# A change to a kernel

A Trainium2 kernel in Tile. Each change is traced through the code before it is run; then its result is given, and at the end why.

## The inputs

From the reference program:

~~~python
D_MODEL = 2048
BATCH = 1
SEQ = 256
DEPTH = 1
N_ATT_HEADS = 8
HEAD_DIM = 128
ATT_WIDTH = N_ATT_HEADS * HEAD_DIM
MOBA_BLOCK = 256
MOBA_TOPK = 3
Q_CHUNK = 128
N_SGU_GROUPS = 8
SGU_GROUP_DIM = 128
SGU_WIDTH = N_SGU_GROUPS * SGU_GROUP_DIM
SGU_CHUNK = 128
IN_SPLITS = (ATT_WIDTH, ATT_WIDTH, ATT_WIDTH, ATT_WIDTH,
             SGU_WIDTH, SGU_WIDTH, SGU_WIDTH,
             D_MODEL, D_MODEL)
IN_WIDTH = 4 * ATT_WIDTH + 3 * SGU_WIDTH + 2 * D_MODEL
EPS = 1e-6
NEG_INF = -1e30
kernel_name = "hybrid_moba_gmlp_gated_layer"
_drawn_inputs = setup_inputs
def setup_inputs(seed: int = 0) -> dict:
    key = jax.random.key(seed)
    ks = jax.random.split(key, 12)
    f32 = jnp.float32
    x = jax.random.normal(ks[0], (BATCH, SEQ, D_MODEL), f32)
    norm_g = 1.0 + 0.02 * jax.random.normal(ks[1], (DEPTH, D_MODEL), f32)
    w_in = jax.random.normal(ks[2], (DEPTH, D_MODEL, IN_WIDTH), f32) * D_MODEL ** -0.5
    q_norm_g = 1.0 + 0.02 * jax.random.normal(ks[3], (DEPTH, HEAD_DIM), f32)
    k_norm_g = 1.0 + 0.02 * jax.random.normal(ks[4], (DEPTH, HEAD_DIM), f32)
    sgu_norm_g = 1.0 + 0.02 * jax.random.normal(ks[5], (DEPTH, SGU_GROUP_DIM), f32)
    w_spatial = jax.random.normal(ks[6], (DEPTH, N_SGU_GROUPS, SGU_CHUNK, SGU_CHUNK), f32) * SGU_CHUNK ** -0.5
    b_spatial = 1.0 + 0.1 * jax.random.normal(ks[7], (DEPTH, N_SGU_GROUPS, SGU_CHUNK), f32)
    w_proj_a = jax.random.normal(ks[8], (DEPTH, ATT_WIDTH, D_MODEL), f32) * ATT_WIDTH ** -0.5
    w_proj_b = jax.random.normal(ks[9], (DEPTH, SGU_WIDTH, D_MODEL), f32) * SGU_WIDTH ** -0.5
    w_out = jax.random.normal(ks[10], (DEPTH, D_MODEL, D_MODEL), f32) * D_MODEL ** -0.5
    return {"x": x, "norm_g": norm_g, "w_in": w_in, "q_norm_g": q_norm_g,
            "k_norm_g": k_norm_g, "sgu_norm_g": sgu_norm_g, "w_spatial": w_spatial,
            "b_spatial": b_spatial, "w_proj_a": w_proj_a, "w_proj_b": w_proj_b,
            "w_out": w_out}
def setup_inputs(seed=0):
    import zlib
    import numpy as np
    out = dict(_drawn_inputs(seed))
    spreads = {}
    factors = {'norm_g': 6.342, 'q_norm_g': 8.0, 'k_norm_g': 8.0, 'sgu_norm_g': 8.0, 'b_spatial': 2.845}
    for name, (base, spread) in spreads.items():
        noise = np.random.default_rng([zlib.crc32(name.encode()), seed]).standard_normal(out[name].shape)
        drawn = base * np.exp(spread * noise) if base else spread * noise
        out[name] = __import__('jax').numpy.asarray(drawn.astype(out[name].dtype))
    for name, factor in factors.items():
        out[name] = (out[name] * factor).astype(out[name].dtype)
    return out
~~~

## The kernel

This version passes the check below.

~~~python
from contextlib import ExitStack
import numpy as np
import concourse.bacc as bacc
import concourse.bass as bass
import concourse.tile as tile
from concourse import mybir
from concourse.bass_utils import run_bass_kernel_spmd
from concourse.masks import make_identity
from concourse._compat import with_exitstack
F32 = mybir.dt.float32
F32R = mybir.dt.float32r
BF16 = mybir.dt.bfloat16
U8 = mybir.dt.uint8
AF = mybir.ActivationFunctionType
ALU = mybir.AluOpType
AX = mybir.AxisListType
P = 128
S = 256
D = 2048
KT = D // P
H = 8
EPS = 1e-6
NEG_INF = -1e30
ATT_SCALE = P ** -0.5
WORDS = 2048
B = 512
COLS = {"q": 0, "k": 1024, "v": 2048, "za": 3072, "ub": 4096, "vb": 5120, "zb": 6144,
        "ga": 7168, "gb": 9216}
SK = (0, 1, 2, 3)
MIXED = (4, 5, 0, 1, 6, 2, 3, 7)
GATE = (5, 0, 1, 6, 2, 3, 4, 7)
OUT = ((0, 1, 4, 2, 5, 3, 6, 7), (4, 0, 1, 5, 2, 3, 6, 7))
FIRST = (0, 1, 4, 5, 6, 2, 3, 7)
FIRST_SK = (2, 3)
NVEC = KT + 2 + H
def schedule():
    s = []
    def quad(name, c, order):
        s.extend(("quad", name, c, kp, n) for n, kp in enumerate(order))
    quad("q", 0, FIRST)
    for name in ("k", "v", "za", "vb", "ub", "zb"):
        quad(name, 0, MIXED)
    for c in range(4):
        quad("g", c, GATE)
        s.extend(("proj", "proj", c, q, q) for q in range(4))
    for c in range(2):
        quad("out", c, OUT[c])
    return s
@with_exitstack
def hybrid_layer_kernel(
    ctx: ExitStack,
    tc: tile.TileContext,
    w: bass.AP,
    xT: bass.AP,
    x: bass.AP,
    wsT: bass.AP,
    sg: bass.AP,
    out: bass.AP,
):
    nc = tc.nc
    G = schedule()
    NG = len(G)
    const = ctx.enter_context(tc.tile_pool(name="const", bufs=1))
    big = ctx.enter_context(tc.tile_pool(name="big", bufs=10))
    unit = ctx.enter_context(tc.tile_pool(name="unit", bufs=10))
    wpool = ctx.enter_context(tc.tile_pool(name="wpool", bufs=6))
    small = ctx.enter_context(tc.tile_pool(name="small", bufs=4))
    psum = ctx.enter_context(tc.tile_pool(name="psum", bufs=1, space=bass.MemoryType.PSUM))
    def slot(dtype, name):
        return big.tile([P, WORDS], dtype, tag="big", name=name)
    def u(name, dtype=F32):
        return unit.tile([P, B], dtype, tag="u", name=name)
    def bank(b, name):
        return psum.tile([P, B], F32, tag=f"b{b}", name=name)
    def f(ap):
        return ap.bitcast(F32)
    raw, wh, wl, th, tl = {}, {}, {}, {}, {}
    def strassen(i):
        if i >= NG or G[i][0] != "quad":
            return False
        if G[i][1] == G[0][1]:
            return G[i][3] in FIRST_SK
        return G[i][3] in SK or (G[i][1] == "g" and G[i][3] == 4)
    def load_piece(i, a, b):
        nc.sync.dma_start(raw[i][:, a:b], w[i, :, a:b])
    def new_raw(i):
        raw[i] = wpool.tile([P, WORDS], F32, tag="raw", bufs=4, name=f"raw{i}")
    def load(i, pieces=1):
        if i >= NG:
            return
        new_raw(i)
        n = WORDS // pieces
        for a in range(pieces):
            load_piece(i, a * n, (a + 1) * n)
    def halve(h, l, r):
        nc.scalar.copy(h, r)
        nc.vector.tensor_tensor(l, r, f(h), op=ALU.subtract)
    def split(i, pieces=1, js=None):
        if i >= NG:
            return
        r = raw[i]
        if not strassen(i):
            if i not in wh:
                wh[i] = wpool.tile([P, WORDS], F32R, tag="wh", bufs=3, name=f"wh{i}")
                wl[i] = wpool.tile([P, WORDS], F32R, tag="wl", bufs=3, name=f"wl{i}")
            n = WORDS // pieces
            for j in js or range(pieces):
                sl = slice(j * n, (j + 1) * n)
                halve(wh[i][:, sl], wl[i][:, sl], r[:, sl])
            return
        t = wpool.tile([P, WORDS], F32, tag="raw", bufs=4, name=f"t{i}")
        two = t[:, 0:2 * B].rearrange("p (a n) -> p a n", a=2)
        nc.vector.tensor_tensor(two, r[:, B:3 * B].rearrange("p (a n) -> p a n", a=2),
                                r[:, None, 0:B].to_broadcast([P, 2, B]), op=ALU.add)
        nc.vector.tensor_tensor(t[:, 2 * B:3 * B], t[:, 0:B], r[:, 2 * B:3 * B], op=ALU.add)
        nc.vector.tensor_tensor(t[:, 3 * B:], t[:, 2 * B:3 * B], r[:, 3 * B:], op=ALU.add)
        wh[i] = wpool.tile([P, 3 * B], F32R, tag="whp", bufs=2, name=f"whp{i}")
        wl[i] = wpool.tile([P, 3 * B], F32R, tag="wlp", bufs=2, name=f"wlp{i}")
        th[i] = wpool.tile([P, WORDS], F32R, tag="wh", bufs=3, name=f"th{i}")
        tl[i] = wpool.tile([P, WORDS], F32R, tag="wl", bufs=3, name=f"tl{i}")
        a, b = slice(0, 2 * B), slice(2 * B, WORDS)
        nc.scalar.copy(wh[i], r[:, B:])
        for sl in (a, b):
            nc.scalar.copy(th[i][:, sl], t[:, sl])
        nc.vector.tensor_tensor(wl[i], r[:, B:], f(wh[i]), op=ALU.subtract)
        for sl in (a, b):
            nc.vector.tensor_tensor(tl[i][:, sl], t[:, sl], f(th[i][:, sl]), op=ALU.subtract)
    X = {}
    def heads(ap):
        return ap.rearrange("p (h d) -> p h d", d=P)
    xv = const.tile([P, NVEC + S], F32, name="xv")
    vec = xv[:, 0:NVEC]
    xt = [slot(F32, f"xt{i}").rearrange("p (k t) -> p k t", t=S) for i in range(2)]
    xu_h, xu_l = [], []
    def load_x(p0, p1):
        nc.sync.dma_start(xt[p0 // 8][:, p0 % 8:(p1 - 1) % 8 + 1, :],
                          xT[:, NVEC + p0 * S:NVEC + p1 * S].rearrange("p (k t) -> p k t", t=S))
    new_raw(0)
    nc.sync.dma_start(xv, xT[:, 0:NVEC + S])
    load_piece(0, 0, B)
    load_piece(0, B, 2 * B)
    load_x(1, 2)
    load_piece(0, 2 * B, WORDS)
    load_x(2, 4)
    load(1, pieces=2)
    load_x(8, 10)
    load(2, pieces=2)
    load_x(10, 12)
    load(3, pieces=2)
    load_x(12, 14)
    load_x(4, 8)
    load_x(14, 16)
    def load_nat():
        X["xn"] = [slot(F32, f"xnat{m}") for m in range(2)]
        for m in range(2):
            nc.sync.dma_start(X["xn"][m], x[m * P:(m + 1) * P, :])
    for i in range(2):
        xu_h.append(slot(F32R, f"xuh{i}").rearrange("p (k t) -> p k t", t=S))
        xu_l.append(slot(F32R, f"xul{i}").rearrange("p (k t) -> p k t", t=S))
    warm = unit.tile([P, B], BF16, tag="u", name="warm")
    nc.vector.memset(warm, 0.0)
    ps_w = bank(0, "ps_w")
    for _ in range(8):
        nc.tensor.matmul(ps_w, warm[:, 0:P], warm, start=True, stop=True)
    def split_x(kp, js=None):
        i, a = kp // 4, 2 * (kp % 4)
        for j in js or range(2):
            src = xv[:, NVEC:] if kp + j == 0 else xt[i][:, a + j, :]
            nc.scalar.activation(xt[i][:, a + j, :], src, AF.Copy, scale=vec[:, 2 * kp + j:2 * kp + j + 1])
        sl = slice(a + js[0], a + js[0] + 1) if js else slice(a, a + 2)
        src = xt[i][:, sl, :]
        nc.scalar.copy(xu_h[i][:, sl, :], src)
        nc.vector.tensor_tensor(xu_l[i][:, sl, :], src, f(xu_h[i][:, sl, :]), op=ALU.subtract)
    ident = const.tile([P, P], F32, name="ident")
    make_identity(nc, ident)
    mhalf = const.tile([P, 8], F32, name="mhalf")
    nc.gpsimd.memset(mhalf, -0.5)
    tri_f = u("tri_f").rearrange("p (h t) -> p h t", t=P)
    nc.gpsimd.memset(tri_f, 1.0)
    nc.gpsimd.affine_select(out=tri_f, in_=tri_f, pattern=[[0, 4], [-1, P]], base=0,
                            channel_multiplier=1, compare_op=ALU.is_ge, fill=0.0)
    tri = const.tile([P, 4, P], U8, name="tri")
    nc.gpsimd.tensor_copy(tri, tri_f)
    gain = const.tile([P, P], F32, name="gain")
    def load_mix():
        X["ws"] = [u(f"ws{c}") for c in range(2)]
        for c in range(2):
            t = heads(X["ws"][c])
            nc.sync.dma_start(t, wsT[:, 4 * c:4 * c + 4, :])
            nc.gpsimd.affine_select(out=t, in_=t, pattern=[[0, 4], [1, P]], base=0,
                                    channel_multiplier=-1, compare_op=ALU.is_ge, fill=0.0)
        nc.sync.dma_start(gain, bass.AP(tensor=sg.tensor, offset=sg.offset, ap=[[0, P], [1, P]]))
    rstd = const.tile([P, 2], F32, name="rstd")
    ssum = const.tile([P, 2], F32, name="ssum")
    def rsqrt(dst, src, n, count):
        ms = small.tile([P, 8], F32, tag="ms", name="ms")
        nc.vector.tensor_scalar(ms[:, :n], src, 1.0 / count, EPS, op0=ALU.mult, op1=ALU.add)
        nc.gpsimd.tensor_tensor(dst, ms[:, :n], mhalf[:, :n], op=ALU.pow)
    def stats():
        for m in range(2):
            t = X["xn"][m]
            nc.scalar.activation(t, t, AF.Square, accum_out=ssum[:, m:m + 1])
        rsqrt(rstd, ssum, 2, D)
    def spare(t):
        return t.rearrange("p (k h) t -> p k h t", h=2)[:, :, 0, P:]
    def forms_4():
        Fs = u("F4").rearrange("p (a k t) -> p a k t", a=4, t=P)
        four_forms(Fs, xt[1][:, 0:2, :])
        X["F4"] = Fs[:, :, 0]
    def halves_4():
        nc.scalar.copy(spare(xu_h[0]), X["F4"])
        nc.vector.tensor_tensor(spare(xu_l[0]), X["F4"], f(spare(xu_h[0])), op=ALU.subtract)
    def forms(src, name):
        Fs = slot(F32, f"F{name}").rearrange("p (a k t) -> p a k t", a=4, t=P)
        four_forms(Fs, src)
        X["F", name] = Fs
    def four_forms(Fs, src):
        X4 = src.rearrange("p (k h) t -> p k h t", h=2)
        a11, a12, a21, a22 = X4[:, :, 0, 0:P], X4[:, :, 1, 0:P], X4[:, :, 0, P:], X4[:, :, 1, P:]
        F = [Fs[:, a] for a in range(4)]
        nc.vector.tensor_tensor(F[0], a22, a21, op=ALU.subtract)
        nc.vector.scalar_tensor_tensor(F[1], F[0], -1.0, a11, op0=ALU.mult, op1=ALU.subtract)
        nc.vector.tensor_tensor(F[2], a11, a21, op=ALU.subtract)
        nc.vector.tensor_tensor(F[3], a12, F[1], op=ALU.add)
    def halves_f(name):
        Fh = X["Fh", name] = slot(F32R, f"Fh{name}").rearrange("p (a k t) -> p a k t", a=4, t=P)
        Fl = X["Fl", name] = slot(F32R, f"Fl{name}").rearrange("p (a k t) -> p a k t", a=4, t=P)
        nc.scalar.copy(Fh, X["F", name])
        nc.vector.tensor_tensor(Fl, X["F", name], f(Fh), op=ALU.subtract)
    def three(acc, hi, lo, bh, bl, start, stop, first=False):
        order = ((lo, bh), (hi, bh), (hi, bl))
        if first:
            order = ((hi, bh), (lo, bh), (hi, bl))
        for n, (a, b) in enumerate(order):
            nc.tensor.matmul(acc, a, b, start=(start and n == 0), stop=(stop and n == 2))
    BLK = {"12": 0, "11": 1, "22": 2, "21": 3}
    def direct(L, hs, ls, i, kp, start, stop):
        t, a = kp // 4, 2 * (kp % 4)
        order = [(c, kh) for c in range(4) for kh in range(2)]
        if i == 0:
            order = [(c, kh) for kh in range(2) for col in (1, 0) for c in (col, 2 + col)]
        for c, kh in order:
            r, col = c // 2, c % 2
            hi = hs[t][:, a + kh, r * P:(r + 1) * P]
            lo = ls[t][:, a + kh, r * P:(r + 1) * P]
            o = BLK[f"{kh + 1}{col + 1}"] * B
            three(L[c], hi, lo, wh[i][:, o:o + B], wl[i][:, o:o + B], start[c == 3] and kh == 0, stop and kh == 1,
                  first=(i == 0))
    def seven(E, L, i, kp, first, last, started, hs, ls, Fh, Fl):
        a = 2 * (kp % 4)
        def A(kh, r):
            return hs[kp // 4][:, a + kh, r * P:(r + 1) * P], ls[kp // 4][:, a + kh, r * P:(r + 1) * P]
        def Fm(n):
            if kp == 4:
                return spare(hs[0])[:, n], spare(ls[0])[:, n]
            return Fh[:, n, kp, :], Fl[:, n, kp, :]
        def W(b):
            o = (BLK[b] - 1) * B
            return wh[i][:, o:o + B], wl[i][:, o:o + B]
        def T(n):
            return th[i][:, n * B:(n + 1) * B], tl[i][:, n * B:(n + 1) * B]
        for acc, (hi, lo), (bh, bl) in ((L[0], A(1, 0), W("21")), (L[1], Fm(3), W("22")), (E[0], A(0, 0), W("11")),
                                       (E[3], Fm(0), T(0)), (E[2], Fm(2), T(1)), (E[1], Fm(1), T(2)),
                                       (L[2], A(1, 1), T(3))):
            three(acc, hi, lo, bh, bl, first if any(acc is e for e in E) else not started, last and any(acc is e for e in E))
    def early(E, name, res=None):
        c11, h, c22, c12 = (u(f"{name}_{n}") for n in ("c11", "h", "c22", "c12"))
        nc.scalar.copy(c11, E[0])
        nc.vector.tensor_tensor(h, E[1], c11, op=ALU.add)
        nc.vector.tensor_tensor(c12, E[3], h, op=ALU.add)
        nc.vector.tensor_tensor(h, E[2], h, op=ALU.add)
        nc.vector.tensor_tensor(c22, E[3], h, op=ALU.add)
        if res:
            for t, r, op in ((c11, res[0], ALU.add), (c12, res[1], ALU.subtract), (h, res[2], ALU.add),
                             (c22, res[3], ALU.subtract)):
                nc.vector.tensor_tensor(t, t, r, op=op)
        return c11, c12, h, c22
    def final_one(L, e, j, sl=slice(0, B)):
        nc.vector.tensor_tensor(e[j][:, sl], L[j][:, sl], e[j][:, sl], op=ALU.subtract if j % 2 else ALU.add)
    def final(L, e):
        for j in range(4):
            final_one(L, e, j)
        c11, c12, h, c22 = e
        return [[c11, c12], [h, c22]]
    def sums(C, name):
        r = [1.0, 1.0] if name == "vb" else [rstd[:, m:m + 1] for m in range(2)]
        for m in range(2):
            for c in range(2):
                ss = small.tile([P, 4], F32, tag="ss", bufs=8, name="ss")
                junk = u("junk")
                for h in range(4):
                    sl = slice(h * P, (h + 1) * P)
                    nc.scalar.activation(junk[:, sl], C[m][c][:, sl], AF.Square, scale=r[m],
                                         accum_out=ss[:, h:h + 1])
                rs = small.tile([P, 4], F32, tag="rs", bufs=8, name="rs")
                rsqrt(rs, ss, 4, P)
                if name != "vb":
                    nc.gpsimd.tensor_scalar(rs, rs, r[m], None, op0=ALU.mult)
                X["rs", name, m, c] = rs
    def norm_qk(name):
        C = X[name]
        for m in range(2):
            for c in range(2):
                for h in range(4):
                    sl = C[m][c][:, h * P:(h + 1) * P]
                    nc.scalar.activation(sl, sl, AF.Copy, scale=X["rs", name, m, c][:, h:h + 1])
    def norm_v():
        C = X["vb"]
        for m in range(2):
            for c in range(2):
                for h in range(4):
                    sl = C[m][c][:, h * P:(h + 1) * P]
                    nc.scalar.activation(sl, sl, AF.Copy, scale=X["rs", "vb", m, c][:, h:h + 1])
                t = heads(C[m][c])
                nc.vector.tensor_tensor(t, t, gain[:, None, :].to_broadcast([P, 4, P]), op=ALU.mult)
    def func(name, fn):
        for m in range(2):
            for c in range(2):
                nc.scalar.activation(X[name][m][c], X[name][m][c], fn, scale=rstd[:, m:m + 1])
    def transpose4(b, src, name):
        ps = bank(b, name)
        for h in range(4):
            nc.tensor.transpose(ps[:, h * P:(h + 1) * P], src[:, h * P:(h + 1) * P], ident)
        return ps.rearrange("p (h t) -> p h t", t=P)
    def turn_qk(name, banks):
        dst = X[name + "T"] = slot(F32, name + "T").rearrange("p (h t) -> p h t", t=S)
        col = KT + (0 if name == "q" else 1)
        for n, (m, c) in enumerate(((0, 0), (1, 0), (0, 1), (1, 1))):
            ps = transpose4(banks[n], X[name][m][c], f"ps_{name}T{m}{c}")
            nc.scalar.activation(dst[:, 4 * c:4 * c + 4, m * P:(m + 1) * P], ps, AF.Copy, scale=vec[:, col:col + 1])
    def score(banks):
        X["S1"] = slot(F32, "S1").rearrange("p (h t) -> p h t", t=S)
        for hg in range(2):
            X["S0", hg] = u(f"S0{hg}").rearrange("p (h t) -> p h t", t=P)
            nc.gpsimd.memset(X["S0", hg], NEG_INF)
        nc.gpsimd.memset(X["S1"][:, :, P:], NEG_INF)
        qT, kT = X["qT"], X["kT"]
        n = 0
        for hg in range(2):
            for c, b in ((0, 0), (1, 0), (1, 1)):
                ps = bank(banks[n % 4], f"ps_s{c}{hg}{b}")
                n += 1
                for h in range(4):
                    nc.tensor.matmul(ps[:, h * P:(h + 1) * P], qT[:, 4 * hg + h, c * P:(c + 1) * P],
                                     kT[:, 4 * hg + h, b * P:(b + 1) * P], start=True, stop=True)
                pv = ps.rearrange("p (h t) -> p h t", t=P)
                dst = X["S0", hg] if c == 0 else X["S1"][:, 4 * hg:4 * hg + 4, b * P:(b + 1) * P]
                if b < c:
                    nc.scalar.copy(dst, pv)
                else:
                    nc.vector.copy_predicated(dst, tri, pv)
    def softmax(hg):
        for c in range(2):
            s = X["S0", hg] if c == 0 else X["S1"][:, 4 * hg:4 * hg + 4, :]
            mx = small.tile([P, 4], F32, tag="mx", name="mx")
            nc.vector.reduce_max(mx, s, axis=AX.X)
            nm = small.tile([P, 4], F32, tag="nm", name="nm")
            nc.vector.tensor_scalar_mul(nm, mx, -ATT_SCALE)
            sm = small.tile([P, 4], F32, tag="sm", name="sm")
            for h in range(4):
                nc.scalar.activation(s[:, h, :], s[:, h, :], AF.Exp, bias=nm[:, h:h + 1], scale=ATT_SCALE,
                                     accum_out=sm[:, h:h + 1])
            rc = X["rc", c, hg] = small.tile([P, 4], F32, tag="rc", bufs=4, name="rc")
            nc.vector.reciprocal(rc, sm)
    def turn_p(hg, banks):
        pt = X["PT", hg] = slot(F32, f"PT{hg}")[:, 0:12 * P].rearrange("p (n h t) -> p n h t", n=3, t=P)
        for n, (c, b) in enumerate(((0, 0), (1, 0), (1, 1))):
            s = X["S0", hg] if c == 0 else X["S1"][:, 4 * hg:4 * hg + 4, :]
            ps = bank(banks[n], f"ps_p{hg}{n}")
            for h in range(4):
                nc.tensor.transpose(ps[:, h * P:(h + 1) * P], s[:, h, b * P:(b + 1) * P], ident)
            nc.scalar.activation(pt[:, n], ps.rearrange("p (h t) -> p h t", t=P), AF.Copy, scale=rstd[:, b:b + 1])
    def attend(hg, banks):
        v, pt = X["v"], X["PT", hg]
        for c in range(2):
            ps = bank(banks[c], f"ps_a{hg}{c}")
            for h in range(4):
                sl = slice(h * P, (h + 1) * P)
                nc.tensor.matmul(ps[:, sl], pt[:, c, h, :], v[0][hg][:, sl], start=True, stop=(c == 0))
                if c == 1:
                    nc.tensor.matmul(ps[:, sl], pt[:, 2, h, :], v[1][hg][:, sl], start=False, stop=True)
            za = X["za"][c][hg]
            for h in range(4):
                sl = slice(h * P, (h + 1) * P)
                nc.scalar.activation(za[:, sl], za[:, sl], AF.Copy, scale=X["rc", c, hg][:, h:h + 1])
            nc.vector.tensor_tensor(za, ps, za, op=ALU.mult)
    def mix(banks):
        for c in range(2):
            for m in range(2):
                vn = X["vb"][m][c]
                ps = bank(banks[2 * c + m], f"ps_m{c}{m}")
                for j in range(4):
                    sl = slice(j * P, (j + 1) * P)
                    nc.tensor.matmul(ps[:, sl], X["ws"][c][:, sl], vn[:, sl], start=True, stop=True)
                for j in range(4):
                    sl = slice(j * P, (j + 1) * P)
                    g = KT + 2 + 4 * c + j
                    nc.scalar.activation(vn[:, sl], ps[:, sl], AF.Identity, bias=vec[:, g:g + 1])
    def spatial():
        for m in range(2):
            for c in range(2):
                nc.vector.tensor_tensor(X["ub"][m][c], X["ub"][m][c], X["vb"][m][c], op=ALU.mult)
    def gate_b():
        for m in range(2):
            for c in range(2):
                nc.vector.tensor_tensor(X["zb"][m][c], X["zb"][m][c], X["ub"][m][c], op=ALU.mult)
    def halves(dst_h, dst_l, ps):
        nc.scalar.copy(dst_h, ps)
        nc.vector.tensor_tensor(dst_l, ps, f(dst_h), op=ALU.subtract)
    def turn_z(name, banks):
        X[name + "h"] = slot(F32R, name + "h").rearrange("p (k t) -> p k t", t=S)
        X[name + "l"] = slot(F32R, name + "l").rearrange("p (k t) -> p k t", t=S)
        for n, (m, c) in enumerate(((0, 0), (1, 0), (0, 1), (1, 1))):
            ps = transpose4(banks[n % len(banks)], X[name][m][c], f"ps_{name}{m}{c}")
            d = (slice(None), slice(4 * c, 4 * c + 4), slice(m * P, (m + 1) * P))
            halves(X[name + "h"][d], X[name + "l"][d], ps)
    def turn_m(c, banks):
        i = c % 2
        for a in ("mh", "ml") + (("mf",) if i == 0 else ()):
            if (a, i) not in X:
                X[a, i] = slot(F32 if a == "mf" else F32R, f"{a}{i}").rearrange("p (k t) -> p k t", t=S)
        for m in range(2):
            ps = transpose4(banks[m % len(banks)], X["m", c][m], f"ps_mT{c}{m}")
            d = (slice(None), slice(c // 2, 8, 2), slice(m * P, (m + 1) * P))
            if i == 0:
                nc.scalar.copy(X["mf", i][d], ps)
            if i == 0 and c == 0 and m == 1:
                continue
            halves(X["mh", i][d], X["ml", i][d], ps)
    def merge(c, Y):
        g = X["g", c]
        for m in range(2):
            nc.vector.tensor_tensor(g[m][0], Y[m], g[m][0], op=ALU.mult)
        for m in range(2):
            nc.vector.tensor_tensor(g[m][1], Y[2 + m], g[m][1], op=ALU.mult)
            nc.vector.tensor_tensor(g[m][0], g[m][0], g[m][1], op=ALU.add)
        X["m", c] = [g[0][0], g[1][0]]
    def mm_rows(acc, hl, i, kts, k0, first, last, by_row=False):
        order = [(kk, m) for kk in range(4) for m in range(2)]
        if by_row:
            order = [(kk, m) for m in range(2) for kk in range(4)]
        for kk, m in order:
            hi, lo = hl(k0 + kk, m)
            three(acc[m], hi, lo, wh[i][:, kk * B:(kk + 1) * B], wl[i][:, kk * B:(kk + 1) * B],
                  first and kk == 0, last and kk == 3)
    xres = {}
    def load_res(c):
        xres[c] = [u(f"xres{c}{j}") for j in range(4)]
        for j, t in enumerate(xres[c]):
            m, o = j // 2, (2 * c + j % 2) * B
            nc.scalar.dma_start(t, x[m * P:(m + 1) * P, o:o + B])
    def post_out(c, L, e):
        for j in range(4):
            m, o = j // 2, (2 * c + j % 2) * B
            pieces = 2 if (c, j) == (1, 3) else 1
            n = B // pieces
            for a in range(pieces):
                sl = slice(a * n, (a + 1) * n)
                final_one(L, e, j, sl)
                nc.sync.dma_start(out[m * P:(m + 1) * P, o + a * n:o + (a + 1) * n], e[j][:, sl])
    first = {}
    for i, g in enumerate(G):
        first.setdefault((g[1], g[2]), i)
    later = {}
    def at(i, fn, *a):
        later.setdefault(i, []).append((fn, a))
    free = {}
    def aux(fn, *a, n0=0, n1=4):
        fn(*a, free["banks"][n0:n1])
    i0 = first["q", 0]
    at(i0 + 2, lambda: forms(xt[0], "x"))
    at(i0 + 2, halves_f, "x")
    at(i0 + 3, forms_4)
    at(i0 + 3, load_nat)
    at(i0 + 6, stats)
    at(i0 + 20, halves_4)
    i0 = first["k", 0]
    at(i0 + 1, sums, None, "q")
    at(i0 + 3, norm_qk, "q")
    i0 = first["v", 0]
    at(i0 + 0, turn_qk, "q", None)
    at(i0 + 1, sums, None, "k")
    at(i0 + 3, norm_qk, "k")
    i0 = first["za", 0]
    at(i0 + 0, turn_qk, "k", None)
    at(i0 + 1, score, None)
    at(i0 + 2, softmax, 0)
    at(i0 + 2, softmax, 1)
    i0 = first["vb", 0]
    at(i0 + 0, turn_p, 0, None)
    at(i0 + 0, turn_p, 1, None)
    at(i0 + 0, func, "za", AF.Silu)
    at(i0 + 1, attend, 0, None)
    at(i0 + 1, attend, 1, None)
    at(i0 + 3, load_mix)
    i0 = first["ub", 0]
    at(i0 + 0, turn_z, "za", None)
    at(i0 + 1, func, "vb", AF.Gelu_apprx_tanh)
    at(i0 + 2, sums, None, "vb")
    at(i0 + 4, norm_v)
    i0 = first["zb", 0]
    at(i0 + 0, mix, None)
    at(i0 + 1, func, "ub", AF.Gelu_apprx_tanh)
    at(i0 + 2, spatial)
    i0 = first["g", 0]
    at(i0 + 1, func, "zb", AF.Silu)
    at(i0 + 2, gate_b)
    at(first["proj", 0] + 0, turn_z, "zb", "late")
    at(first["proj", 3] + 1, turn_m, 0, "L01")
    at(first["proj", 3] + 1, turn_m, 2, "L23")
    at(first["proj", 3] + 2, lambda: forms(X["mf", 0], "m"))
    at(first["proj", 3] + 2, halves_f, "m")
    at(first["proj", 3] + 2, turn_m, 1, "L01")
    at(first["out", 0] + 0, turn_m, 3, "L3")
    at(first["out", 0] + 0, load_res, 0)
    at(first["out", 1] - 1, load_res, 1)
    ordered = ExitStack()
    ordered.enter_context(tc.manual_schedule(engines={mybir.EngineType.Activation, mybir.EngineType.DVE}))
    split_x(0, [0])
    split(0, 4, [0])
    split(0, 4, [1])
    split_x(0, [1])
    split(0, 4, [2])
    split(0, 4, [3])
    split_x(FIRST[1])
    split(1, 4)
    split_x(FIRST[2])
    def fac(name):
        if name == "out":
            return [X.get(("mh", i)) for i in range(2)], [X.get(("ml", i)) for i in range(2)]
        return xu_h, xu_l
    def direct22(i):
        return any(not strassen(j) for j in range(i - G[i][4], i))
    E, L = [0, 2, 4, 3], [1, 5, 6, 7]
    e = None
    for i, (kind, name, c, kp, n) in enumerate(G):
        if i == 8:
            ordered.close()
        if i:
            load(i + 3)
        split(i + 2, 2 if i < 2 else 1)
        for pair in {0: FIRST[3:4], 1: FIRST[4:7], 3: FIRST[7:]}.get(i, ()):
            split_x(pair)
        if kind == "quad":
            if n == 0:
                if i and G[i - 1][0] == "quad":
                    E, L = L, E
                Lt = [bank(b, f"acc_{name}{c}_{j}") for j, b in enumerate(L[:3])]
                Et = None
            if len(Lt) == 3 and not strassen(i):
                Lt.append(bank(L[3], f"acc_{name}{c}_3"))
            if strassen(i) and Et is None:
                Et = [bank(b, f"seven_{name}{c}_{j}") for j, b in enumerate(E)]
            if strassen(i):
                sk = FIRST_SK if i < 8 else SK
                last = 4 if name == "g" else sk[-1]
                f8 = "m" if name == "out" else "x"
                seven(Et, Lt, i, kp, kp == sk[0], kp == last, n > 0, *fac(name), X["Fh", f8], X["Fl", f8])
                if kp == last:
                    e = early(Et, f"{name}{c}", xres.get(c) if name == "out" else None)
            else:
                direct(Lt, *fac(name), i, kp, (n == 0, not direct22(i)), n == 7)
            if n == 7:
                if name == "out":
                    post_out(c, Lt, e)
                elif name == "g":
                    X["g", c] = final(Lt, e)
                    for m in range(2):
                        for j in range(2):
                            nc.scalar.activation(X["g", c][m][j], X["g", c][m][j], AF.Sigmoid,
                                                 scale=rstd[:, m:m + 1])
                else:
                    X[name] = final(Lt, e)
        elif kind == "proj":
            if n % 2 == 0:
                Y = (Y if n else []) + [bank(E[n + m], f"y{n}_{c}{m}") for m in range(2)]
            z = ("za", "zb")[n // 2]
            def hl(k, m):
                return (X[z + "h"][:, k, m * P:(m + 1) * P], X[z + "l"][:, k, m * P:(m + 1) * P])
            mm_rows(Y[n // 2 * 2:], hl, i, None, 4 * (n % 2), n % 2 == 0, n % 2 == 1)
            if n == 3:
                merge(c, Y)
        for fn, a in later.pop(i, []):
            a = list(a)
            if fn is sums:
                a[0] = X[a[1]]
            elif a and fn in (turn_qk, score, turn_p, attend, turn_z, mix, turn_m):
                if a[-1] is None:
                    a[-1] = list(E)
                    if fn is turn_p and a[0] == 1:
                        a[-1] = [E[3], E[0], E[1]]
                    if fn is attend:
                        a[-1] = E[2 * a[0]:]
                elif a[-1] == "late":
                    a[-1] = E[2:4]
                elif a[-1] == "L01":
                    a[-1] = L[0:2]
                elif a[-1] == "L23":
                    a[-1] = L[2:4]
                elif a[-1] == "L3":
                    a[-1] = L[3:4]
            fn(*a)
def weight_stream(w_in, w_proj_a, w_proj_b, w_out):
    g = []
    wi = w_in.reshape(KT, P, -1)
    wo = w_out.reshape(KT, P, -1)
    pa = w_proj_a.reshape(8, P, -1)
    pb = w_proj_b.reshape(8, P, -1)
    for kind, name, c, kp, n in schedule():
        if kind == "quad":
            if name == "g":
                c0 = [COLS["ga"] + c * B, COLS["gb"] + c * B]
            elif name == "out":
                c0 = [2 * c * B, (2 * c + 1) * B]
            else:
                c0 = [COLS[name], COLS[name] + B]
            src = wo if name == "out" else wi
            blk = {f"{a + 1}{b + 1}": src[kp + 8 * a, :, c0[b]:c0[b] + B] for a in range(2) for b in range(2)}
            g.append(np.concatenate([blk["12"], blk["11"], blk["22"], blk["21"]], axis=1))
        else:
            q = n % 2
            g.append((pa, pb)[n // 2][4 * q:4 * q + 4, :, c * B:(c + 1) * B].transpose(1, 0, 2).reshape(P, WORDS))
    return np.ascontiguousarray(np.stack(g))
def kernel(x, norm_g, w_in, q_norm_g, k_norm_g, sgu_norm_g, w_spatial, b_spatial,
           w_proj_a, w_proj_b, w_out):
    x = np.asarray(x)
    xs = x[0]
    pair = [kp + 8 * h for kp in range(8) for h in range(2)]
    ins = {
        "w": weight_stream(*(np.asarray(a)[0] for a in (w_in, w_proj_a, w_proj_b, w_out))),
        "xT": np.ascontiguousarray(np.concatenate(
            [np.asarray(norm_g)[0].reshape(KT, P)[pair].T, np.asarray(q_norm_g)[0][:, None],
             np.asarray(k_norm_g)[0][:, None], np.asarray(b_spatial)[0].T,
             xs.reshape(S, KT, P)[:, pair].transpose(2, 1, 0).reshape(P, KT * S)], axis=1)),
        "x": np.ascontiguousarray(xs),
        "wsT": np.ascontiguousarray(np.asarray(w_spatial)[0].transpose(2, 0, 1)),
        "sg": np.ascontiguousarray(np.asarray(sgu_norm_g)[0]),
    }
    nc = bacc.Bacc("TRN2", target_bir_lowering=False, num_devices=1)
    args = [nc.dram_tensor(f"in_{n}", a.shape, mybir.dt.from_np(a.dtype), kind="ExternalInput").ap()
            for n, a in ins.items()]
    args.append(nc.dram_tensor("out_0", (S, D), F32, kind="ExternalOutput").ap())
    with tile.TileContext(nc) as tc:
        hybrid_layer_kernel(tc, *args)
    r = run_bass_kernel_spmd(nc, [{f"in_{n}": a for n, a in ins.items()}], core_ids=[0])
    return r.results[0]["out_0"].reshape(x.shape)
~~~

## The check

Each version is built for the chip and then run in the instruction-level simulator with its race detector on. The run must end, and the outputs must be finite and agree with the reference within bounds. A version can fail by a data race, a semaphore race, a deadlock, NaN or inf, wrong values, a read of memory that it has not written, or a refusal by the build. The simulator fills memory that was never written with NaN and refuses most reads of bytes that still belong to an earlier tile. Tile gives a tile its slot at its first write; tiles of one tag take their slots in the order in which the code first writes them, while other ready work may be reordered; a deadlock over slots is found when the kernel is built.

## Change 1, to the kernel above

~~~diff
--- before.py
+++ after.py
@@ -30,16 +30,16 @@
 MIXED = (4, 5, 0, 1, 6, 2, 3, 7)
 GATE = (5, 0, 1, 6, 2, 3, 4, 7)
 OUT = ((0, 1, 4, 2, 5, 3, 6, 7), (4, 0, 1, 5, 2, 3, 6, 7))
-FIRST = (0, 1, 4, 5, 6, 2, 3, 7)
-FIRST_SK = (2, 3)
+PLAIN = (0, 1, 2, 3, 4, 5, 6, 7)
+FIVE = ("k", "g")
 NVEC = KT + 2 + H
 def schedule():
     s = []
     def quad(name, c, order):
         s.extend(("quad", name, c, kp, n) for n, kp in enumerate(order))
-    quad("q", 0, FIRST)
+    quad("q", 0, PLAIN)
     for name in ("k", "v", "za", "vb", "ub", "zb"):
-        quad(name, 0, MIXED)
+        quad(name, 0, GATE if name in FIVE else MIXED)
     for c in range(4):
         quad("g", c, GATE)
         s.extend(("proj", "proj", c, q, q) for q in range(4))
@@ -76,11 +76,9 @@
         return ap.bitcast(F32)
     raw, wh, wl, th, tl = {}, {}, {}, {}, {}
     def strassen(i):
-        if i >= NG or G[i][0] != "quad":
+        if i >= NG or G[i][0] != "quad" or G[i][1] == G[0][1]:
             return False
-        if G[i][1] == G[0][1]:
-            return G[i][3] in FIRST_SK
-        return G[i][3] in SK or (G[i][1] == "g" and G[i][3] == 4)
+        return G[i][3] in SK or (G[i][1] in FIVE and G[i][3] == 4)
     def load_piece(i, a, b):
         nc.sync.dma_start(raw[i][:, a:b], w[i, :, a:b])
     def new_raw(i):
@@ -143,13 +141,12 @@
     load_piece(0, 2 * B, WORDS)
     load_x(2, 4)
     load(1, pieces=2)
+    load_x(4, 8)
+    load(2, pieces=2)
     load_x(8, 10)
-    load(2, pieces=2)
+    load(3, pieces=2)
     load_x(10, 12)
-    load(3, pieces=2)
-    load_x(12, 14)
-    load_x(4, 8)
-    load_x(14, 16)
+    load_x(12, 16)
     def load_nat():
         X["xn"] = [slot(F32, f"xnat{m}") for m in range(2)]
         for m in range(2):
@@ -468,19 +465,19 @@
     def aux(fn, *a, n0=0, n1=4):
         fn(*a, free["banks"][n0:n1])
     i0 = first["q", 0]
-    at(i0 + 2, lambda: forms(xt[0], "x"))
-    at(i0 + 2, halves_f, "x")
-    at(i0 + 3, forms_4)
     at(i0 + 3, load_nat)
+    at(i0 + 4, lambda: forms(xt[0], "x"))
+    at(i0 + 5, halves_f, "x")
+    at(i0 + 5, forms_4)
+    at(i0 + 6, halves_4)
     at(i0 + 6, stats)
-    at(i0 + 20, halves_4)
     i0 = first["k", 0]
     at(i0 + 1, sums, None, "q")
-    at(i0 + 3, norm_qk, "q")
+    at(i0 + 5, norm_qk, "q")
     i0 = first["v", 0]
     at(i0 + 0, turn_qk, "q", None)
     at(i0 + 1, sums, None, "k")
-    at(i0 + 3, norm_qk, "k")
+    at(i0 + 5, norm_qk, "k")
     i0 = first["za", 0]
     at(i0 + 0, turn_qk, "k", None)
     at(i0 + 1, score, None)
@@ -504,7 +501,7 @@
     at(i0 + 2, spatial)
     i0 = first["g", 0]
     at(i0 + 1, func, "zb", AF.Silu)
-    at(i0 + 2, gate_b)
+    at(i0 + 7, gate_b)
     at(first["proj", 0] + 0, turn_z, "zb", "late")
     at(first["proj", 3] + 1, turn_m, 0, "L01")
     at(first["proj", 3] + 1, turn_m, 2, "L23")
@@ -522,9 +519,10 @@
     split_x(0, [1])
     split(0, 4, [2])
     split(0, 4, [3])
-    split_x(FIRST[1])
-    split(1, 4)
-    split_x(FIRST[2])
+    for kp in range(1, 4):
+        split_x(kp)
+        if kp < 2:
+            split(kp, 4)
     def fac(name):
         if name == "out":
             return [X.get(("mh", i)) for i in range(2)], [X.get(("ml", i)) for i in range(2)]
@@ -539,8 +537,8 @@
         if i:
             load(i + 3)
         split(i + 2, 2 if i < 2 else 1)
-        for pair in {0: FIRST[3:4], 1: FIRST[4:7], 3: FIRST[7:]}.get(i, ()):
-            split_x(pair)
+        if i < 4:
+            split_x(i + 4)
         if kind == "quad":
             if n == 0:
                 if i and G[i - 1][0] == "quad":
@@ -552,16 +550,19 @@
             if strassen(i) and Et is None:
                 Et = [bank(b, f"seven_{name}{c}_{j}") for j, b in enumerate(E)]
             if strassen(i):
-                sk = FIRST_SK if i < 8 else SK
-                last = 4 if name == "g" else sk[-1]
+                last = 4 if name in FIVE else SK[-1]
                 f8 = "m" if name == "out" else "x"
-                seven(Et, Lt, i, kp, kp == sk[0], kp == last, n > 0, *fac(name), X["Fh", f8], X["Fl", f8])
+                seven(Et, Lt, i, kp, kp == SK[0], kp == last, n > 0, *fac(name), X["Fh", f8], X["Fl", f8])
                 if kp == last:
                     e = early(Et, f"{name}{c}", xres.get(c) if name == "out" else None)
             else:
                 direct(Lt, *fac(name), i, kp, (n == 0, not direct22(i)), n == 7)
             if n == 7:
-                if name == "out":
+                if i < 8:
+                    X[name] = [[u(f"{name}{m}{j}") for j in range(2)] for m in range(2)]
+                    for j in range(4):
+                        nc.scalar.copy(X[name][j // 2][j % 2], Lt[j])
+                elif name == "out":
                     post_out(c, Lt, e)
                 elif name == "g":
                     X["g", c] = final(Lt, e)
~~~

### Trace

1. Hunks in order.
 - Constants: `FIRST` becomes `PLAIN` (0 to 7 in order). `FIVE = ("k", "g")`, so k now runs in `GATE` order.
 - `strassen`: never true for q, and true for kp 4 in k and g.
 - `load_x`: the order and pieces of the DMAs into `xt`.
 - The q hooks: `forms`, `halves_f`, `forms_4` and `halves_4` move to i = 4, 5, 5, 6. This alters the write order on tag `big` and overwrites part of `xu_h[0]`/`xu_l[0]` earlier.
 - `norm_qk` moves from +3 to +5, and `gate_b` from g+2 to g+7 (lifetimes on tag `u`).
 - The `split_x` calls before and inside the loop are reordered.
 - `seven`'s first/last flags change, and q's result becomes four ACT copies from PSUM into `u` tiles.

2. Inputs. The pieces are p 1, 2–3, 4–7, 8–9, 10–11 and 12–15, with p 0 in `xv`. `load_x(12, 16)` gives `xt[1][:, 4:8]` and `load_x(4, 8)` gives `xt[0][:, 4:8]`; nothing is missing or doubled. Before the loop `split_x` covers kp 0, 1, 2, 3; inside, `split_x(i + 4)` covers 4 to 7 at i = 0 to 3. q's trip i reads kp = i: trip 0 reads kp 0, trip 4 reads kp 4 (split at i = 0), trip 7 reads kp 7 (split at i = 3). Each producer stands before its reader.

3. Does all-direct q accumulate correctly? At i = 0, `Lt` gets banks 1, 5, 6, and `not strassen(i)` appends bank 7. `direct22(0)` runs over an empty range, so start is True for all four banks at kh = 0. At i = 1 to 7 `n == 0` is False and `direct22` is True, so no later start clears anything. Stop falls at n = 7. Each bank holds one 512-column fp32 group, exactly 2 KiB, so no other group shares its zero region.

4. Are the four copies the right blocks and sign? In `direct`, c = 2·row + column, and `final_one` takes `L[j]` positively for every j. The copy puts `Lt[j]` in `X["q"][j // 2][j % 2]`, matching `[[c11, c12], [h, c22]]`. Here `e` is not needed, and `Et` remains None throughout q.

5. k, i = 8 to 15, order 5, 0, 1, 6, 2, 3, 4, 7. The swap gives E = [1, 5, 6, 7], L = [0, 2, 4, 3]. kp 5 is direct and starts all four L banks. kp 0 starts the E banks on q's former banks, released by q's copies; kp 4 (n = 6) stops them and calls `early`. `L[0..2]` then receive `not started` = False, and kp 7 stops the group. `L[3]` gets only direct contributions. The flags agree.

6. `Fm` for kp 4 reads `spare(hs[0])`. When is it written, and what does it destroy? `forms_4` at i = 5 reads `xt[1][:, 0:2]`, scaled by `split_x(4)` at i = 0. `halves_4` at i = 6 copies into even k, tokens 128–255 of `xu_h[0]`, that is a21 of kp 0 to 3. Direct reads of that block occur at q trips 0 to 3, all earlier in code, so the write waits for those matmuls. Afterwards kp 0 to 3 always take `seven`, whose `A` calls are (1,0), (0,0), (1,1); a21 is never read. k's kp 4 reads at i = 14. The out quads use `X["mh"]` and never run kp 4 in `seven`.

7. `forms` and its halves. At i = 4 all of `xt[0]` has been scaled. The first user of `X["Fh", "x"]` is k's kp 0 at i = 9, after i = 5. With q never strassen, no trip below 8 asks for it.

8. Tag `big`, 10 slots. Write order: xt0, xt1, four xu tiles, xnat0, xnat1, Fx, Fh, Fl: eleven. Fl needs a release. xt0's last reader is `forms` at i = 4, ahead of Fl's subtract on the same manually ordered DVE, and the ACT reads of xt0 come earlier still. Fl can take that slot. Later qT, kT and S1 find xt1, xnat0, xnat1 and Fx released.

9. Manual order reaches `split(9)` at i = 7, a strassen split. Tag `raw`: raw9, raw10 and t9 fit in four, since raw7 and raw8 were released by their splits. th9 follows wh6, wh7, wh8 in three slots, so ACT waits for trip 6's matmuls. Those need wh6/wl6 and `split_x(6)`, both earlier in ACT's and DVE's order. q's copies come after on ACT and wait for trip 7, whose inputs also stand earlier. No cycle forms. Three consecutive strassen trips (kp 2, 3, 4) meet the two-slot `whp`: each tile is released by its own trip's matmuls.

10. Tag `u`, 10 slots, around q and k. F4 is released after i = 6. q's four tiles live until `turn_qk` at v+0, and k's `early` at i = 14 adds four: eight, with the junk tiles from k+1 already releasable. `norm_qk` at +5 follows `sums` at +1 and precedes `turn_qk` at the next quad's +0, for q and for k. The eight `rs` slots hold q's four and k's four.

11. Tag `u` in g0: does the later `gate_b` starve it? At g+6 (kp 4) `early` first-writes c11, h, c12, c22. Then zb holds 4 slots and ub 4; vb went after `spatial`, and ws after `mix`. c11 and h take slots 9 and 10. c12 has none until ub is released, and ub's last reader is `gate_b`, which stands after `early` in code.

12. Is that a deadlock? `gate_b` writes zb in place and first-writes no `u` tile, so the in-order rule over first writes does not hold it behind c12. Its operands come from `func("zb")` at g+1 and `spatial` at zb+2, neither of which depends on `early`. `ordered.close()` ran at i = 8, so DVE is not in manual order and ready work may pass a blocked instruction. `gate_b` goes ahead, four ub slots are released, and c12 and c22 proceed. The cost is a stall.

13. Does the delay break PSUM order? `turn_z("zb", "late")` at g+8 takes E[2:4], and proj's Y takes E[0], E[1]; both wait for `early`, which waits only for `gate_b`. `turn_z` reads zb after `gate_b`. The chain is acyclic.

14. Operands and accuracy. The new ACT copies read fp32 PSUM into SBUF; the Trainium skill's PSUM page permits ScalarE to read PSUM. q becomes fully direct in three-term products; k gains one more seven-product pair, the arithmetic g already uses. Scores grow with the gains of 8, but no coarser format enters, so values should stay close.

15. No certain fault was found. The riskiest new access is c12's slot in g0, closed by `gate_b` being in-place, ready and free to pass after `ordered.close()`. The forecast is a pass, with the slot deadlock as the main residual risk.

Verdict before the run: it passes the check (chance of passing: 83 in 100).

### Result

The version passed the check.

## Why change 1 passed

A near version deadlocked:

~~~text
DeadlockException: Deadlock detected!
Tile ps_a00_1736 (needed by I-1737, InstMatmult from kernel.py::380) is waiting for a slot of tag 'b0' of pool 'psum' (bufs=1); all of that tag's slots are held by seven_vb0_0_1711.
Tile ps_a01_1746 (needed by I-1747, InstMatmult from kernel.py::380) is waiting for a slot of tag 'b2' of pool 'psum' (bufs=1); all of that tag's slots are held by seven_vb0_1_1712.
Tile ps_a10_1760 (needed by I-1761, InstMatmult from kernel.py::380) is waiting for a slot of tag 'b4' of pool 'psum' (bufs=1); all of that tag's slots are held by seven_vb0_2_1713.
[cut]
~~~

From that version to this one (the hunks that bear on the fault; 8 others are left out):

~~~diff
--- before.py
+++ after.py
@@ -31,7 +31,6 @@
 GATE = (5, 0, 1, 6, 2, 3, 4, 7)
 OUT = ((0, 1, 4, 2, 5, 3, 6, 7), (4, 0, 1, 5, 2, 3, 6, 7))
-FIRST = (0, 1, 4, 5, 6, 2, 3, 7)
-FIRST_SK = (2, 3)
-FIVE = ("vb", "g")
+PLAIN = (0, 1, 2, 3, 4, 5, 6, 7)
+FIVE = ("k", "g")
 NVEC = KT + 2 + H
 def schedule():
@@ -39,5 +38,5 @@
     def quad(name, c, order):
         s.extend(("quad", name, c, kp, n) for n, kp in enumerate(order))
-    quad("q", 0, FIRST)
+    quad("q", 0, PLAIN)
     for name in ("k", "v", "za", "vb", "ub", "zb"):
         quad(name, 0, GATE if name in FIVE else MIXED)
~~~

The risky place is a quad in `GATE` order: `GATE` puts kp 0 second, so `seven` first-writes all four E banks at trip 1, before that trip's hooks run, and `early` reads them only at trip 6.

In the near version `FIVE = ("vb", "g")` does this to vb, whose E is [0, 2, 4, 3]. The hooks at vb+1 are `attend`, which takes those banks. So `ps_a00`, `ps_a01` and `ps_a10` stand behind `seven_vb0_0`, `_1` and `_2` in b0, b2 and b4, as the message says.

Those banks are released by `early`. It needs four `u` slots, yet za holds four, v four and `load_mix`'s ws two: all ten. v is released only by `attend`. That half of the cycle is cut from the message, so it is likely rather than shown.

With `FIVE = ("k", "g")`, vb keeps `MIXED`, where kp 4 and 5 are direct and `seven` starts at trip 2, after `attend`. The kernel before the change had the same order. k's hooks, `sums` and `norm_qk`, take no bank, and g's first bank user, `turn_z`, comes after `early`. The deciding rule, first writes of one tag in code order, is the stated rule of the check; the message shows it at work.

On a chip. No chip run of this version is shown, and a pass in the simulator leaves that open.

The trace in hindsight. The forecast was right. Steps 5, 10 and 13 carry most of it, covering k's banks, the `u` count and g's later bank users; none asked whether a hook takes E banks between `seven`'s first write and `early`, the near version's fault. Step 13 is false in "which waits only for `gate_b`": `early` also waits for the `seven` matmuls whose banks it reads. Step 12 rested on the scheduler letting `gate_b` pass the blocked c12; the pass settles that doubt in this build, along with the `big` slots of step 8 and the manual order of step 9.

When a product order is changed so that a quad's second set of PSUM banks is first written earlier, list every hook in that quad which takes those banks, and check that it is written before them or that the read releasing them does not need slots which the hook itself, or work that waits for the hook, must free.
